# A change to a kernel

A Trainium2 kernel in raw Bass. Each change is traced through the code before it is run; then its result is given, and at the end why.

## The inputs

From the reference program:

~~~python
D_MODEL = 1024
BATCH = 1
SEQ = 512
DEPTH = 2
GRID_W = 64
CTX_LEN = 256
N_MIXERS = 4
Q_BLOCK = 128
ROPE_BASE = 10000.0
EPS = 1e-6
F32 = jnp.float32
MLA_HEADS = 16
MLA_Q_RANK = 384
MLA_KV_RANK = 256
MLA_NOPE = 64
MLA_ROPE = 32
MLA_V = 64
MLA_WIDTH = MLA_HEADS * MLA_V
GLA_HEADS = 4
GLA_DK = D_MODEL // 2
GLA_DV = D_MODEL
GLA_GATE_RANK = 16
GLA_GATE_NORM = 16.0
GLA_CHUNK = 64
GQA_HEADS = 16
GQA_KV_HEADS = 4
GQA_HEAD_DIM = 64
GQA_WIDTH = GQA_HEADS * GQA_HEAD_DIM
SSD_INNER = 2 * D_MODEL
SSD_HEAD_DIM = 64
SSD_HEADS = SSD_INNER // SSD_HEAD_DIM
SSD_GROUPS = 4
SSD_STATE = 128
SSD_CONV = 5
SSD_CHUNK = 64
SSD_XBC = SSD_INNER + 2 * SSD_GROUPS * SSD_STATE
N_EVEN = (DEPTH + 1) // 2
N_ODD = DEPTH // 2
SSM_WIDTH = D_MODEL // 4
SSM_GROUP = 16
SSM_GROUPS = SSM_WIDTH // SSM_GROUP
SSM_STATE = 64
GMLP_WIDTH = D_MODEL - SSM_WIDTH
GMLP_HEAD = 128
GMLP_HEADS = GMLP_WIDTH // GMLP_HEAD
CHUNK = 128
EVEN_IN = SSM_WIDTH + 2 * GMLP_WIDTH
CONV_WIDTH = 3
D_FF = 2816
def setup_inputs(seed=0):
    out = dict(first_inputs(seed))
    for name, value in second_inputs(seed + 1).items():
        if name != "x":
            out[name + "_2"] = value
    return out
def setup_inputs(seed=0):
    import zlib
    import numpy as np
    out = dict(_drawn_inputs(seed))
    spreads = {}
    factors = {'mla_q_norm': 8.0,
     'mla_kv_norm': 8.0,
     'gla_b_gf': 4.978,
     'gla_b_gb': 5.019,
     'gla_o_norm': 3.257,
     's5_b_glu_2': 31.568}
    for name, (base, spread) in spreads.items():
        noise = np.random.default_rng([zlib.crc32(name.encode()), seed]).standard_normal(out[name].shape)
        drawn = base * np.exp(spread * noise) if base else spread * noise
        out[name] = __import__('jax').numpy.asarray(drawn.astype(out[name].dtype))
    for name, factor in factors.items():
        out[name] = (out[name] * factor).astype(out[name].dtype)
    return out
~~~

## The kernel

This version passes the check below. Parts that the changes do not touch are left out, as marked.

~~~python
from contextlib import ExitStack
import numpy as np
import concourse.bass as bass
from concourse import mybir
D, T, TC = 1024, 512, 256
N = T + TC
P = 128
KD = D // P
TX, TCX, TN = T // P, TC // P, N // P
H, NOPE, ROPE, HV = 16, 64, 32, 64
QR, KVR = 384, 256
GH, GK, GV = 4, 128, 256
GATE_NORM = 16.0
LEVELS = [1, 2, 4, 8, 16, 32, 64]
SG = 8
SW = D // 4
GM = 6
# ... lines 18 to 24 left out
BANKS2 = 4
# ... lines 26 to 43 left out
SPLITS += [("mix0", 8), ("gm", 6), ("s5", 2)]
# ... lines 45 to 48 left out
SAT, HAT, _at, _hat = {}, {}, 0, 0
for _n, _w in SPLITS:
    SAT[_n], HAT[_n] = _at, _hat
    _at += _w
    _hat += 0 if _n in LATE else _w
LAT = {n: 8 * i for i, n in enumerate(LATE)}
RESID = ["l0", "l1", "f1", "ev", "f00", "f01", "od", "f10", "f11"]
RAT = {n: 8 * i for i, n in enumerate(RESID)}
PAIRS = H // 2
UNITS = [(2 * p + i, q) for p in range(PAIRS) for q in range(TN) for i in range(2)]
NU = len(UNITS)
def unit_keys(q):
# ... lines 61 to 67 stand in the diff
    return [i for i, at in enumerate(places) if at == l]
class Plan:
    def __init__(self):
        self.index, self.free, self.first, self.count = {}, [], [], []
# ... lines 72 to 84 stand in the diff
                start, weights_n = self.first[self.index[again]], self.count[self.index[again]]
            else:
                weights_n = len(weights)
                for w in weights:
                    if len(self.split) % UT == 0:
                        self.units.append(("split", len(self.split) // UT))
                    self.split.append(w)
            self.first.append(start)
            self.count.append(weights_n)
            for i in range(start, start + weights_n):
                self.last[("split", i // UT)] = len(self.free) - 1
        def ada(layer, j, slots=None):
            for half in range(2):
                self.units.append(("raw", self.ada))
                self.last[("raw", self.ada)] = len(self.free)
                self.ada += 1
            tile(("ada", layer, j), [("arow", 12 * layer + j + 1)], slots=slots)
        def ada_t(layer, j, slots=None):
            tile(("adaT", layer, j), [("mod", 12 * layer + j + 1)], slots=slots)
        def ktiles(name, m, k=KD):
# ... lines 105 to 122 left out
        def queries0(h, slots=None):
            tile(("Q", h), [("q_nope", h + 1), ("q_rope", h + 1)], [("uq", k, h) for k in range(3)], slots=slots)
        def keys0(p, slots=None):
# ... lines 126 to 133 left out
            tile(("S", u), [("p", u + 1)], slots=[u % 2])
# ... lines 135 to 187 left out
        for m in range(8):
            tile(("l1", m), [("resid", RAT["l1"] + m + 1)], ktiles("wout1", m))
        norm("f1")
        norm("mix0")
        for m in range(2):
            tile(("su", m), [("su", m + 1)], ktiles("ein", m))
        for w in range(3):
            for j in SX_AT[w]:
                tile(("sx", j), [("sx", j + 1)])
            wt = [("ein", k, 8 + 2 * w + m) for k in range(KD) for m in range(2)]
# ... lines 198 to 210 stand in the diff
            for f in range(2):
                for j in range(FH):
                    tile(("up", l, f, j), [("conv", 4 * ((2 * l + f) * FH + j + 1))],
                         ktiles(f"up{l}", f * FH + j) + ktiles(f"up{l}", 2 * FH + f * FH + j))
                    if f == j == 0:
                        norm(f"ffn{l}")
                for m in range(8):
                    tile(("dn", l, f, m), [("resid", RAT[f"f{l}{f}"] + m + 1)],
                         [(f"dn{l}", f * FH + k, m) for k in range(FH)])
        ffn(0)
# ... lines 221 to 225 left out
        for m in range(8):
            tile(("od", m), [("resid", RAT["od"] + m + 1)], ktiles("oout", m))
# ... lines 228 to 230 left out
        self.unit_at = {u: i for i, u in enumerate(self.units)}
# ... lines 232 to 240 left out
PLAN = Plan()
class Serial:
    def __init__(self, engine, sem, own):
        self.engine, self.sem, self.own, self.counts = engine, sem, own, {}
    def __call__(self, instruction, name=None):
# ... lines 246 to 251 left out
def build(nc, a):
    fp32, fp22 = mybir.dt.float32, mybir.dt.float32r
    ALU, ACT, AX = mybir.AluOpType, mybir.ActivationFunctionType, mybir.AxisListType
    plan = PLAN
    ctx = ExitStack()
    sems = {}
    def sem(name):
        if name not in sems:
            sems[name] = ctx.enter_context(nc.semaphore("s_" + name))
        return sems[name]
    def sb(name, shape, dt=fp32):
        return ctx.enter_context(nc.sbuf_tensor(name, [P] + shape, dt))
    def place(at, name, shape, dt=fp32):
        scope = ExitStack()
        if at:
            scope.enter_context(nc.sbuf_tensor(f"before_{name}", [P, at], fp32))
        t = scope.enter_context(nc.sbuf_tensor(name, [P] + shape, dt))
        scope.close()
        return t
    with ctx:
# ... lines 272 to 274 left out
        X = sb("X", [KD, T])
# ... lines 276 to 278 left out
        sq = sb("sq", [3, N])
        acc, rstd = sb("acc", [N]), sb("rstd", [N])
# ... lines 281 to 295 left out
        small = place(34816, "small", [3, 8])
        Ahi, Alo = place(20992, "Ahi", [KD, N], fp22), place(27136, "Alo", [KD, N], fp22)
        gR, masks = place(33280, "gR", [N]), place(34048, "masks", [8, P])
        ghi, glo = place(2048, "ghi", [KD, T], fp22), place(6144, "glo", [KD, T], fp22)
        wg = place(10240, "wg", [2, 512])
        gv, S = place(11264, "gv", [TN, GV]), place(12800, "S", [2, 4, GV])
        ex = place(14848, "ex", [2, 2, T])
        gk, bF, nB = (place(16896 + N * i, n, [N]) for i, n in enumerate(["gk", "bF", "nB"]))
        kT = place(19200, "kT", [N])
        gG = place(19968, "gG", [2, T])
        gq, At, Am = (place(T * i, n, [T]) for i, n in enumerate(["gq", "At", "Am"]))
        edge = place(3 * T, "edge", [20])
        Fhi, Flo = place(0, "Fhi", [FH, T], fp22), place(5632, "Flo", [FH, T], fp22)
        cv = place(11264, "cv", [3, 2, T])
        tmp = place(33280, "tmp", [2, 2 * T])
        lB, lC = place(0, "lB", [2, 2, P]), place(512, "lC", [2, SG, 32])
        glw = place(1024, "glw", [2, SW])
        gmw, bs = place(1536, "gmw", [GM, P]), place(2304, "bs", [GM, P])
        U = place(3072, "U", [2, T])
        wS = place(4096, "wS", [TX, 2, SG, P])
        mst = place(12288, "mst", [TX])
# ... lines 317 to 330 stand in the diff
        split_at = []
        @block.sync
        def _(sy):
            ns = {}
            for c, (kind, i) in enumerate(plan.units):
                if c >= RAW:
                    was, j = plan.units[c - RAW]
                    if was == "split":
                        sy.wait_ge(sem("wlo"), j + 1)
                    else:
                        sy.wait_ge(sem("psum"), plan.last[(was, j)] + 1)
                sy.dma_start(raw[:, c % RAW, :], a["units"][c]).then_inc(sem(f"ld{c % RAW}"), 16)
            for k in range(KD):
                sy.wait_ge(sem("out"), k + 1)
                sy.dma_start(a["out"][:, k, :], X[:, k, :]).then_inc(sem("stored"), 16)
            sy.wait_ge(sem("stored"), 16 * KD)
        @block.tensor
        def _(pe):
            at = [0]
            def tile(key):
                n = plan.index[key]
                assert n == at[0], (key, n, at[0])
                at[0] += 1
                if plan.before[n] is not None:
                    for name, value in plan.free[plan.before[n]]:
                        pe.wait_ge(sem(name), value)
                return PS[plan.slot[n]]
            def done(last):
                last.then_inc(sem("psum"), 1)
            seen = [-1]
            def weights(key, i, n=P):
                w = plan.first[plan.index[key]] + i
                s, j = w // UT, w % UT
                if s > seen[0]:
                    pe.wait_ge(sem("wlo"), s + 1)
                    seen[0] = s
                return (x[:, s % CONV, j * P:j * P + n] for x in (whi, wlo))
            def product(out, stat, mov, first, last):
                (sh, sl), (mh, ml) = stat, mov
                nc.tensor.matmul(out, sh, mh, start=first, stop=False)
                nc.tensor.matmul(out, sh, ml, start=False, stop=False)
                return nc.tensor.matmul(out, sl, mh, start=False, stop=last)
            def linear(key, hi, lo, k_at, ready, cols, offset=0, ks=None, col0=0):
                ps = PS[plan.slot[plan.index[key]]]
                ks = ks or list(range(plan.count[plan.index[key]]))
                for i, k in enumerate(ks):
                    if ready is not None:
                        pe.wait_ge(sem("lo"), ready + i)
# ... lines 379 to 438 left out
            pe.wait_ge(sem("lo"), SAT["ckv"] + 2)
# ... lines 440 to 453 left out
                ps = tile(("S", u))
# ... lines 455 to 592 left out
            def s5_in(j):
                ps = tile(("sx", j))
# ... lines 595 to 597 left out
                for i in range(2):
                    last = nc.tensor.matmul(ps[:, i * T:(i + 1) * T], lB[r, j // 4, i, :], U[r, j // 4, :],
                                            start=True, stop=True)
                done(last)
            for m in range(2):
                tile(("su", m))
                done(linear(("su", m), Ahi, Alo, 0, SAT["mix0"] + 1, XO))
            for w in range(3):
                for j in SX_AT[w]:
                    s5_in(j)
                ps = tile(("mv", w))
                for t in range(TX):
                    for k in range(KD):
                        wt = tuple(weights(("mv", w), 2 * k, 2 * P))
                        tok = tuple(x[:, k, t * P:(t + 1) * P] for x in (Ahi, Alo))
                        last = product(ps[:, t * 256:(t + 1) * 256], tok, wt, k == 0, k == KD - 1)
                done(last)
# ... lines 615 to 644 stand in the diff
                for f in range(2):
                    for j in range(FH):
                        tile(("up", l, f, j))
                        for part in range(2):
                            last = linear(("up", l, f, j), *((Ahi, Alo) if l else (Bhi, Blo)), 0, SAT[f"ffn{l}"] + 1, XO, offset=KD * part,
                                          ks=list(range(KD)), col0=T * part)
                        done(last)
                        if f == j == 0:
                            norm(f"ffn{l}")
                    for m in range(8):
                        tile(("dn", l, f, m))
                        done(linear(("dn", l, f, m), Fhi, Flo, 0, SAT[f"act{l}{f}"] + 1, XO))
            ffn(0)
            for m in range(8):
                tile(("ch", m))
                for part in range(2):
                    last = linear(("ch", m), Ahi, Alo, 0, SAT["mix1"] + 1, XO, offset=KD * part,
                                  ks=list(range(KD)), col0=T * part)
                done(last)
# ... lines 664 to 674 left out
        def _(ac):
# ... lines 676 to 680 left out
            ac.dma_start(X[:, :, :], a["xT"]).then_inc(sem("xl"), 16)
            ac.dma_start(CX[:, :, :], a["ctxT"]).then_inc(sem("cl"), 16)
            nc.scalar.preload_act_table_set(LOG_EXP)
            do = Serial(ac, sem, "act")
            converted = [0]
            def convert(n):
                while converted[0] < plan.nsplit:
# ... lines 688 to 697 left out
                    if s >= CONV:
                        ac.wait_ge(sem("psum"), plan.last[("split", s - CONV)] + 1)
                    nc.scalar.activation(whi[:, s % CONV, :], raw[:, c % RAW, :], ACT.Copy).then_inc(sem("whi"), 1)
                    converted[0] += 1
                    split_at.append(n)
            def psum(key):
                n = plan.index[key]
                convert(n - 1)
                ac.wait_ge(sem("psum"), n + 1)
                if key[0] in EAGER:
                    convert(n)
                return PS[plan.slot[n]]
            def act(out, in_, f, bias=None, scale=1.0, sem_name=None, accum=None):
                kw = {} if accum is None else {"accum_out": accum}
                if bias is not None:
                    kw["bias"] = bias
                do(nc.scalar.activation(out, in_, f, scale=scale, **kw), sem_name)
            def squares(name, tiles, waits):
                i = NI[name]
                for k in range(NORMS[i][1]):
# ... lines 718 to 724 left out
                    for src, c0, c1 in tiles(k):
                        act(sq[:, g % 3, c0:c1], src, ACT.Square, sem_name="n_sq")
# ... lines 727 to 736 left out
            def high(dst):
                ac.wait_ge(sem("hf"), split[0] + 1)
                act(dst, hf[:, split[0] % 2, 0:dst.shape[-1]], ACT.Copy, sem_name="hi")
                split[0] += 1
            ac.wait_ge(sem("consts"), 64)
            ac.wait_ge(sem("cz"), 1)
            act(cnd[:, :, 0:2], v_("cond", 0, 16).rearrange("p (k c) -> p k c", c=2), ACT.Silu, sem_name="cnd")
# ... lines 744 to 752 left out
            for m in range(5):
                ps = psum(("c", m))
                act(craw[:, m, :], ps[:, 0:N], ACT.Copy, sem_name="craw")
            squares("cq", lambda k: [(craw[:, k, :], 0, N)], lambda k: [])
            squares("ckv", lambda k: [(craw[:, 3 + k, :], 0, N)], lambda k: [])
            for m in range(8):
                ps = psum(("gate0", m))
                act(gate0[:, m, :], ps[:, 0:N], ACT.Silu, sem_name="gate0")
# ... lines 761 to 770 left out
            ac.dma_start(acc[:, :], a["rope"]).then_inc(sem("rope"), 16)
            psum("kr")
            sc = float(NOPE + ROPE) ** -0.5
            def queries0(h):
                ps = psum(("Q", h))
                r = (slice(0, 64), slice(64, 128))[h % 2]
                act(Q[r, h // 2 % 2, h % 2, :], ps[r, 0:N], ACT.Copy, sem_name="q_nope")
# ... lines 778 to 783 left out
            for t in range(TN):
                ps = psum(("v", t))
                act(V[:, t, :], ps[:, :], ACT.Copy, sem_name="v")
            nc.scalar.preload_act_table_set(LOG_EXP)
            def softmax(u):
                n = P * len(unit_keys(UNITS[u][1]))
                ps = psum(("S", u))
                if u >= 3:
                    ac.wait_ge(sem("psum"), plan.index[("PT", u - 3)] + 1)
# ... lines 793 to 795 left out
            def normalise(u):
                ac.wait_ge(sem("rc"), u + 1)
                n = P * len(unit_keys(UNITS[u][1]))
                act(Pr[:, u % 3, 0:n], Pr[:, u % 3, 0:n], ACT.Copy, None, small[:, 2, u % 8:u % 8 + 1], "pn")
            def pair_high(p):
                ac.wait_ge(sem("og"), TN * p + TN)
                act(Ohi[:, p, :], gate0[:, p, :], ACT.Copy, sem_name="oh")
# ... lines 803 to 828 left out
            act(gR[0:32, :], ps[0:32, 0:N], ACT.Copy, sem_name="gr")
# ... lines 830 to 844 left out
            for h in range(GH):
                ps = psum(("gk", h))
                act(gk[:, :], ps[:, 0:N], ACT.Copy, sem_name="gk")
                for l in range(8):
                    for t in here(GV_AT, l):
                        ps = psum(("gv", h, t))
                        act(gv[:, 2 * t:2 * t + 2, :], ps[:, 0:T].rearrange("p (i v) -> p i v", i=2), ACT.Copy, sem_name="gv")
                    for m in here(GG_AT, l):
                        ps = psum(("gg", h, m))
                        act(gG[:, m, :], ps[:, 0:T], ACT.Copy, sem_name="gg")
# ... lines 855 to 857 left out
                act(edge[:, 10:20], edge[:, 0:10], ACT.Exp, sem_name="kx")
# ... lines 859 to 865 left out
                act(kT[:, :], ps[:, 0:N], ACT.Copy, sem_name="kT")
# ... lines 867 to 869 left out
                act(decayed_kT[1], ps[:, 0:N], ACT.Copy, sem_name="kT")
                act(gG[:, :, :], gG[:, :, :], ACT.Silu, sem_name="gs")
# ... lines 872 to 874 left out
                for m in range(2):
                    ps = psum(("go", h, m))
                    act(ex[:, 1, m, :], ps[:, 0:T], ACT.Copy, sem_name="go")
# ... lines 878 to 886 left out
            for t, n in [(lB, "lB"), (lC, "lC"), (glw, "glw")]:
                ac.dma_start(t[tuple([slice(None)] * len(t.shape))], a[n]).then_inc(sem("s5c"), 16)
            ac.wait_ge(sem("sp_a"), 1)
            act(sp[:, 1, :], v_("log_dt", 0, 8), ACT.Exp, sem_name="sp_b")
            ac.wait_ge(sem("sp_a"), 2)
            act(sp[:, 3, :], sp[:, 2, :], ACT.Exp, sem_name="sp_b")
            ac.wait_ge(sem("sp_a"), 3)
            act(sp[:, 7, :], sp[:, 6, :], ACT.Sin, sem_name="sp_b")
            act(sp[:, 8, :], sp[:, 9, :], ACT.Sin, sem_name="sp_b")
# ... lines 896 to 898 left out
            squares("f1", only, lambda k: [("resid", RAT["l1"] + k + 1)])
            for t, n in [(gmw, "gmw"), (bs, "bs")]:
                ac.dma_start(t[tuple([slice(None)] * len(t.shape))], a[n]).then_inc(sem("evc"), 16)
            root("f1")
            squares("mix0", only, lambda k: [("resid", RAT["f1"] + k + 1)])
            root("mix0")
            for k in range(KD):
                high(Ahi[:, k, 0:T])
            for m in range(2):
                ps = psum(("su", m))
                act(U[:, m, :], ps[:, 0:T], ACT.Copy, sem_name="su")
            for w in range(3):
                for j in SX_AT[w]:
                    psum(("sx", j))
                ps = psum(("mv", w))
                act(mV[:, :, w * 256:(w + 1) * 256], ps[:, :].rearrange("p (t v) -> p t v", t=TX),
                    ACT.Gelu_apprx_tanh, sem_name="mv")
            nc.scalar.preload_act_table_set(LOG_EXP)
            for t in range(TX):
# ... lines 918 to 936 stand in the diff
                i = NI[name]
                def ahead(k):
                    ac.wait_ge(sem("resid"), RAT[before] + k + 1)
                    act(hi[:, k, 0:T], X[:, k, :], ACT.Copy, None, v_(gain, k), "ah")
                    g3 = NK[i] + k - 3
                    j = max(x for x in range(len(NORMS)) if NK[x] <= g3)
# ... lines 943 to 949 stand in the diff
            def ffn(l):
                for f in range(2):
                    for r in range(FH + 2):
                        if r < FH:
                            ps = psum(("up", l, f, r))
                            if f == r == 0:
                                root(f"ffn{l}")
                            j = (2 * l + f) * FH + r
                            if j >= 3:
                                ac.wait_ge(sem("hf"), hf_of(j - 3))
                            ac.wait_ge(sem("scaled"), j + 1)
                            for part in range(2):
                                c = (part * 2 + f) * FH + r
                                act(cv[:, j % 3, part, :], ps[:, part * T:(part + 1) * T], ACT.Identity,
                                    v_(f"ffn_b{l}", c), v_(f"ffn_w{l}", 88 + c), "ca")
                        if 1 <= r <= FH:
                            j = (2 * l + f) * FH + r - 1
                            ac.wait_ge(sem("conv"), 4 * j + 4)
                            act(tmp[:, j % 2, 0:T], cv[:, j % 3, 0, :], ACT.Silu, sem_name="se")
# ... lines 969 to 976 left out
            for r in range(10):
                if r < 8:
# ... lines 979 to 984 left out
                    act(cv[:, r % 3, 0, :], ps[:, 0:T], ACT.Copy, sem_name="oc")
                if 1 <= r <= 8:
                    m = r - 1
                    ac.wait_ge(sem("ch"), m + 1)
                    act(tmp[:, m % 2, 0:T], cv[:, m % 3, 1, :], ACT.Identity, v_("od_b", m), v_("od_w", 16 + m), "oa")
                if r >= 2:
                    high(Fhi[:, r - 2, :])
            feed("ffn1", "ffn_g1", ("od",), "od", Ahi)
            ffn(1)
            for m in range(8):
                psum(("dn", 1, 1, m))
            squares("f2", only, lambda k: [("resid", RAT["f11"] + k + 1)])
            root("f2")
        @block.gpsimd
        def _(po):
            def add(h, l):
# ... lines 1001 to 1020 stand in the diff
                                        ALU.subtract).then_inc(sem("ol"), 1)
            def before_split(n):
                while lowered[0] < PAIRS and n >= plan.index[("PT", 12 * lowered[0] + 16) if lowered[0] < PAIRS - 1 else ("O", PAIRS - 1, TN - 1)]:
# ... lines 1024 to 1037 stand in the diff
                po.wait_ge(sem("whi"), s + 1)
                nc.gpsimd.tensor_tensor(wlo[:, s % CONV, :], raw[:, plan.unit_at[("split", s)] % RAW, :],
                                        whi[:, s % CONV, :].bitcast(fp32), ALU.subtract).then_inc(sem("wlo"), 1)
                if not masked and s * UT >= plan.first[plan.index[("mv", 0)]]:
                    masked = True
                    po.wait_ge(sem("evc"), 16 * 2)
                    nc.gpsimd.affine_select(out=gmw[:, :, :], in_=gmw[:, :, :], compare_op=ALU.is_ge, fill=0.0,
                                            base=0, pattern=[[0, GM], [1, P]], channel_multiplier=-1)\
                        .then_inc(sem("gmw"), 1)
        @block.vector
        def _(ve):
            do = Serial(ve, sem, "dve")
            TTi, TSi, STTi = nc.vector.tensor_tensor, nc.vector.tensor_scalar, nc.vector.scalar_tensor_tensor
            def tt(out, x, y, op, s=None):
                do(TTi(out, x, y, op), s)
            def ts(out, x, s1, s2, op0, op1=None, s=None):
                do(TSi(out, x, s1, s2, op0, op1) if op1 is not None else TSi(out, x, s1, None, op0), s)
            def stt(out, x, sc, y, op0, op1, s=None):
                do(STTi(out, x, sc, y, op0, op1), s)
            def psum(key):
                ve.wait_ge(sem("psum"), plan.index[key] + 1)
                return PS[plan.slot[plan.index[key]]]
            ADD, SUB, MUL, MAX, MIN = ALU.add, ALU.subtract, ALU.mult, ALU.max, ALU.min
            nsq = [0]
            def sums(name):
# ... lines 1063 to 1065 left out
                if i:
                    ve.wait_ge(sem("psum"), plan.index[("ss", NORMS[i - 1][0])] + 1)
                for k in range(1, k_):
                    ve.wait_ge(sem("n_sq"), nsq[0] + per * (k + 1))
# ... lines 1070 to 1074 left out
            def low():
                dst, i = waiting.pop(0)
                hi, lo = dst
                ve.wait_ge(sem("hi"), i + 1)
# ... lines 1079 to 1083 left out
            def queued(hi, lo):
                waiting.append(((hi, lo), made[0]))
                made[0] += 1
            def flush():
                while waiting:
                    low()
            def apply(name, src, gain, hi, lo, n, extra=None):
                i = NI[name]
                ve.wait_ge(sem("n_rs"), 2 * i + 2)
# ... lines 1093 to 1102 left out
            def modulated(name, layer, hi, lo):
                i = NI[name]
                ve.wait_ge(sem("n_rs"), 2 * i + 2)
                for k in range(KD):
                    b = to_split(N)
                    for c, (src, s) in enumerate([(X, slice(0, T)), (CX, slice(T, N))]):
                        tt(b[:, s], src[:, k, :], rstd[:, s], MUL)
                        ts(b[:, s], b[:, s], sc1[:, layer, 2 * k + c:2 * k + c + 1], mod[:, layer, 2 * k + c:2 * k + c + 1],
                           MUL, ADD, s="hf" if c else None)
# ... lines 1112 to 1125 left out
            ve.wait_ge(sem("consts"), 64)
# ... lines 1127 to 1134 left out
            ve.wait_ge(sem("craw"), 5)
# ... lines 1136 to 1144 left out
            ve.wait_ge(sem("rope"), 16)
# ... lines 1146 to 1164 left out
            def inverse(u):
                ve.wait_ge(sem("p"), u + 1)
                do(nc.vector.reciprocal(small[:, 2, u % 8:u % 8 + 1], small[:, 1, u % 8:u % 8 + 1]), "rc")
            def out(p, q):
                ps = psum(("O", p, q))
                g = gate0[:, p, q * P:(q + 1) * P]
                ve.wait_ge(sem("gate0"), p + 1)
# ... lines 1172 to 1179 left out
            for u in range(NU):
# ... lines 1181 to 1189 left out
                ps = psum(("PT", u))
                do(nc.vector.tensor_copy(PT[:, i, 0:n], ps[:, 0:n]), ("pta", "ptb")[i])
                if i:
                    if q in (1, 3) and p + 1 < PAIRS:
                        q_rope(2 * p + 2 + q // 2)
                    if q == 2 and p + 1 < PAIRS:
                        k_odd(p + 1)
                    if q in (0, 4):
                        ada(*more[2 * p + q // 4])
                    if q in (2, 5):
# ... lines 1200 to 1209 stand in the diff
                resid(("l0", m), m, mod[:, 0, 32 + 2 * m:33 + 2 * m])
                ps = psum(("l0", m))
                stt(CX[:, m, :], ps[:, T:N], mod[:, 0, 33 + 2 * m:34 + 2 * m], CX[:, m, :], MUL, ADD, "residc")
            sums("n1")
            modulated("n1", 1, Ahi, Alo)
            def decay(h, d):
                ps = psum((("gf", "gb")[d], h))
                b = (bF, nB)[d]
                ve.wait_ge(sem("g_log"), 6 * h + 3 * d + 1)
                ts(b[:, :], ps[:, 0:N], v_(("b_gf", "b_gb")[d], h), 0.0, ADD, MIN, s="g_min")
                ve.wait_ge(sem("g_log"), 6 * h + 3 * d + 3)
                tt(b[:, :], b[:, :], ex[:, d, :, :].rearrange("p a t -> p (a t)")[:, 0:N], SUB)
                pre = ex[:, 0, :, :].rearrange("p a t -> p (a t)")
                for c in range(5):
                    s = slice(c * P, (c + 1) * P) if c < 4 else slice(T, N)
                    w = s.stop - s.start
                    if d == 0:
                        do(nc.vector.tensor_tensor_scan(b[:, s], ones[:, 0:w], b[:, s], 0.0, MUL, ADD))
                    else:
                        do(nc.vector.tensor_tensor_scan(pre[:, s], ones[:, 0:w], b[:, s], 0.0, MUL, ADD))
# ... lines 1230 to 1232 left out
            for h in range(GH):
                ve.wait_ge(sem("kx"), 11 * h) if h else None
# ... lines 1235 to 1251 left out
                def masked(l):
# ... lines 1253 to 1256 left out
                    if l and h + l > 1:
                        ve.wait_ge(sem("ladd"), 7 * h + l - 1)
                    tt(dst, src, m, MUL, "lev")
                ve.wait_ge(sem("glc"), 32)
                exponents(1)
                masked(0)
                ve.wait_ge(sem("gk"), h + 1)
                for l in range(1, 8):
# ... lines 1265 to 1268 left out
                    ve.wait_ge(sem("lx"), 7 * h + l)
# ... lines 1270 to 1274 left out
                for d in range(2):
                    ve.wait_ge(sem("kx"), 11 * h + 6 + 5 * d)
                    e = ex[:, d, :, :].rearrange("p a t -> p (a t)")
                    tt(e[:, 0:N], e[:, 0:N], gk[:, :], MUL, "kd")
                for j in range(2):
                    ve.wait_ge(sem("qx"), 2 * h + j + 1)
# ... lines 1281 to 1297 left out
                ve.wait_ge(sem("gs"), h + 1)
# ... lines 1299 to 1304 left out
            ve.wait_ge(sem("s5c"), 16 * 3)
            lr, li = col(0), v_("lam_im", 0, 8)
            ts(lr, v_("lam_re", 0, 8), -1e-4, None, MIN, s="sp_a")
            ve.wait_ge(sem("sp_b"), 1)
# ... lines 1309 to 1323 left out
            ve.wait_ge(sem("sp_b"), 4)
# ... lines 1325 to 1350 left out
            do(nc.vector.tensor_copy(lC[:, 0, :, :], t0), "lZ")
# ... lines 1352 to 1356 left out
            for b in LEVELS:
                shape = [P, SG, b]
                cm, sm = (tab[:, i, :, b - 1:b].to_broadcast(shape) for i in range(2))
                cs, sn = (tab[:, i, :, 0:b] for i in range(2))
                t0, t1 = (tmp[:, 0, i * 512:i * 512 + SG * b].rearrange("p (g o) -> p g o", g=SG) for i in range(2))
                tt(t0, cs, cm, MUL)
                tt(t1, sn, sm, MUL)
                tt(tab[:, 0, :, b:2 * b], t0, t1, SUB)
                tt(t0, cs, sm, MUL)
                tt(t1, sn, cm, MUL)
                tt(tab[:, 1, :, b:2 * b], t0, t1, ADD, "tab")
            for m in range(6, 8):
                resid(("l1", m), m, mod[:, 1, 32 + 2 * m:33 + 2 * m])
            do(nc.vector.tensor_copy(step.rearrange("p (g t) -> p g t", g=SG), sp[:, 3, :].rearrange("p (g o) -> p g o", o=1).to_broadcast([P, SG, P])))
            do(nc.vector.memset(step.rearrange("p (g t) -> p g t", g=SG)[:, :, 0], 0.0))
            sums("f1")
            ve.wait_ge(sem("n_rs"), 2 * NI["f1"] + 2)
            for k in range(KD):
                stt(X[:, k, :], X[:, k, :], v_("final_g", k), rstd[:, 0:T], MUL, MUL, "resid")
            ts(small2[:, 0:1], eps1[:, 0:1], 1.0, None, MUL, s="n_use")
# ... lines 1377 to 1407 stand in the diff
                    tt(col(26), gr, ct, MUL)
                    tt(col(27), gi, st_, MUL)
                    tt(col(24), col(26), col(27), SUB)
                    tt(col(26), gi, ct, MUL)
                    tt(col(27), gr, st_, MUL)
                    tt(col(25), col(26), col(27), ADD)
                    for i in range(2):
# ... lines 1415 to 1434 stand in the diff
                b = to_split(T)
                tt(b, e, U[:, c, :], MUL, "hf")
                queued(Ehi[:, c, :], Elo[:, c, :])
            flush()
            def feed(name, gain, end, hi, lo):
                i = NI[name]
                ve.wait_ge(sem("psum"), plan.index[("ss", NORMS[i - 1][0])] + 1)
                def ahead(k):
                    ve.wait_ge(sem("ah"), LAT[name] + k + 1)
                    stt(lo[:, k, 0:T], X[:, k, :], v_(gain, k), hi[:, k, 0:T].bitcast(fp32), MUL, SUB, "lo")
                    if k:
                        ve.wait_ge(sem("n_sq"), nsq[0] + k + 1)
                        g = NK[i] + k
# ... lines 1448 to 1454 stand in the diff
                nsq[0] += 8
            def used():
                ts(small2[:, 0:1], eps1[:, 0:1], 1.0, None, MUL, s="n_use")
            def scaled(ps, name):
                r2 = rstd[:, 0:T].rearrange("p (o t) -> p o t", o=1).to_broadcast([P, 2, T])
                both = ps[:, :].rearrange("p (o t) -> p o t", o=2)
                tt(both, both, r2, MUL, name)
            def ffn(l):
                for f in range(2):
                    for r_ in range(FH + 1):
                        if r_ < FH:
                            ps = psum(("up", l, f, r_))
                            j = (2 * l + f) * FH + r_
                            if f == r_ == 0:
                                ve.wait_ge(sem("n_rs"), 2 * NI[f"ffn{l}"] + 2)
# ... lines 1470 to 1472 left out
                            for part in range(2):
                                ve.wait_ge(sem("ca"), 2 * j + part + 1)
# ... lines 1475 to 1479 left out
                        if r_:
                            j = (2 * l + f) * FH + r_ - 1
                            ve.wait_ge(sem("se"), j + 1)
# ... lines 1483 to 1493 left out
            for r_ in range(9):
                if r_ < 8:
                    ps = psum(("ch", r_))
                    if r_ == 0:
                        ve.wait_ge(sem("n_rs"), 2 * NI["mix1"] + 2)
                    scaled(ps, "squared")
                    ve.wait_ge(sem("oc"), r_ + 1)
                    tt(cv[:, r_ % 3, 1, :], cv[:, r_ % 3, 0, :], ps[:, T:2 * T], MUL, "ch")
                if r_:
# ... lines 1503 to 1505 left out
                    ve.wait_ge(sem("oa"), m + 1)
# ... lines 1507 to 1519 left out
            ve.wait_ge(sem("n_rs"), 2 * NI["f2"] + 2)
# ... lines 1521 to 1548 left out
def _arrays(w):
# ... lines 1550 to 1595 left out
    lB, lC = np.zeros((P, 2, 2, P), np.float32), np.zeros((P, 2, SG, 32), np.float32)
    for j in range(SG):
        for g in range(2):
            for r, (b, c) in enumerate([("s5_b_re_2", "s5_c_re_2"), ("s5_b_im_2", "s5_c_im_2")]):
                at = 32 * (j % 4) + 16 * g
# ... lines 1601 to 1625 left out
~~~

## The check

Each version is built for the chip and then run in the instruction-level simulator with its race detector on. The run must end, and the outputs must be finite and agree with the reference within bounds. A version can fail by a data race, a semaphore race, a deadlock, NaN or inf, wrong values, a read of memory that it has not written, or a refusal by the build. The simulator fills memory that was never written with NaN and refuses most reads of bytes that still belong to an earlier tile. The race detector takes semaphore waits and drains, with what follows from them, as order. Queue order serves between TensorE's matmuls and transposes, except in the row-tile case below; on another engine it does not order a compute instruction's write after an earlier compute instruction's read, whatever the distance. It also counts as data races, when nothing orders them, two engines on one PSUM bank and 32-partition quadrant, reads included; two matmuls from different row tiles of one tiling mode into one bank and quadrant; and two Pool instructions in which different Q7 cores both read or both write the same 16 partitions, the cores being counted from each operand's start partition. A wait on an engine's compute instruction covers its earlier compute instructions. Most reads of SBUF or PSUM bytes last written under another tensor's name are refused, padding included.

## Change 1, to the kernel above

~~~diff
--- before.py
+++ after.py
@@ -61,7 +61,7 @@
     return list(range(TN)) if q < TX else list(range(TX, TN))
 LOG_EXP = "natural_log_exp_and_others"
 GV_AT, GG_AT = [0, 1, 2], [3, 4]
-BACK = 5
+TURN = [4, 5, 6, 7, 0, 1, 2, 3]
 SX_AT = [[0, 1, 2], [3, 4, 5], [6, 7]]
 EV_K = [2, 3, 4, 5, 6, 7, 0, 1]
 def here(places, l):
@@ -72,13 +72,17 @@
         self.split, self.units, self.ada = [], [], 0
         self.last = {}
         self.slot, self.before, self.in_slot, self.turn = [], [], {}, 0
-        def tile(key, free, weights=(), again=None, slots=None):
+        def tile(key, free, weights=(), again=None, slots=None, beside=None):
             self.index[key] = n = len(self.free)
             self.free.append(free)
-            slot = (slots or range(BANKS2))[self.turn % len(slots or range(BANKS2))]
-            self.turn += 1
+            if beside is None:
+                slot = (slots or range(BANKS2))[self.turn % len(slots or range(BANKS2))]
+                self.turn += 1
+                self.before.append(self.in_slot.get(slot))
+            else:
+                slot = self.slot[self.index[beside]]
+                self.before.append(None)
             self.slot.append(slot)
-            self.before.append(self.in_slot.get(slot))
             self.in_slot[slot] = n
             start = len(self.split)
             if again is not None:
@@ -198,13 +202,18 @@
             tile(("mv", w), [("mv", w + 1)], wt)
         for m in range(GM):
             tile(("mu", m), [("mu", m + 1)], ktiles("ein", 2 + m))
-        for m in range(GM):
-            tile(("mg", m), [("mg", m + 1)])
-        for c in range(2):
-            tile(("sy", c), [("sy", c + 1)])
+        for i in range(GM // 2):
+            tile(("mg", i), [("mg", 2 * i + 2)])
+        for c in (1, 0):
+            tile(("sy", c), [("sy", 2 - c)])
+        rows = lambda i, ks: [("eout", k, m) for k in ks for m in (2 * i, 2 * i + 1)]
+        for i in range(2):
+            tile(("eva", i), [], rows(i, EV_K[:2]))
         for c in range(2):
             tile(("glu", c), [("glu", c + 1)])
-        for m in range(8):
+        for i in range(2):
+            tile(("evb", i), [("resid", RAT["ev"] + 2 * i + 2)], rows(i, EV_K[2:]), beside=("eva", i))
+        for m in range(4, 8):
             tile(("ev", m), [("resid", RAT["ev"] + m + 1)],
                  [("eout", k, m) for k in EV_K])
         def ffn(l):
@@ -317,14 +326,20 @@
         mV, mU = place(12544, "mV", [TX, GM * P]), place(15616, "mU", [GM, T])
         tab = place(18688, "tab", [2, SG, P])
         sp = place(20736, "sp", [32, SG])
-        spare = place(20992, "spare", [KD, 2 * P])
+        back_at = [place(23040, "back0", [2, T]), place(24064, "back1", [2, T]), place(20992, "back2", [2, T]),
+                   place(22016, "back3", [2, T])]
         Ehi, Elo = place(25088, "Ehi", [KD, T], fp22), place(29184, "Elo", [KD, T], fp22)
         Bhi, Blo = place(14336, "Bhi", [KD, T], fp22), place(18432, "Blo", [KD, T], fp22)
         step = tmp[:, 0, :]
+        nC = tmp[:, 1, 768:1024].rearrange("p (g o) -> p g o", o=32)
         level_ex = [ex[:, 0, :, :], ex[:, 1, :, :],
                     sq[:, :, :].rearrange("p a t -> p (a t)")[:, 0:2 * T].rearrange("p (i t) -> p i t", i=2)]
         decayed_kT = [kT[:, :], sq[:, 0, :]]
-        wtmp = sq[:, :, :].rearrange("p a t -> p (a t)")[:, 0:2 * T]
+        sq_row = sq[:, :, :].rearrange("p a t -> p (a t)")
+        wtmp = sq_row[:, 0:2 * T]
+        turned = [(b[:, 0, :], b[:, 1, :]) for b in back_at]
+        turned += [(sq_row[:, 0:T], sq_row[:, T:2 * T]), (sq_row[:, 2 * T:3 * T], sq_row[:, 3 * T:4 * T]),
+                   (tmp[:, 0, 0:T], tmp[:, 0, T:2 * T]), (acc[:, 0:T], rstd[:, 0:T])]
         def v_(name, i=0, n=1):
             return vec[:, VAT[name][0] + i:VAT[name][0] + i + n]
         block = ctx.enter_context(nc.Block())
@@ -615,30 +630,47 @@
             for m in range(GM):
                 tile(("mu", m))
                 done(linear(("mu", m), Ahi, Alo, 0, None, XO))
-            for m in range(GM):
-                ps = tile(("mg", m))
+            for i in range(GM // 2):
+                ps = tile(("mg", i))
                 pe.wait_ge(sem("mvn"), TX)
                 pe.wait_ge(sem("gmw"), 1)
-                for t in range(TX):
-                    last = nc.tensor.matmul(ps[:, t * P:(t + 1) * P], mV[:, t, m * P:(m + 1) * P], gmw[:, m, :],
-                                            start=True, stop=True)
+                for m in (2 * i, 2 * i + 1):
+                    for t in range(TX):
+                        o = (m - 2 * i) * T + t * P
+                        last = nc.tensor.matmul(ps[:, o:o + P], mV[:, t, m * P:(m + 1) * P], gmw[:, m, :],
+                                                start=True, stop=True)
                 done(last)
-            for c in range(2):
+            for c in (1, 0):
                 ps = tile(("sy", c))
-                pe.wait_ge(sem("lZ"), 2)
+                pe.wait_ge(sem("lZ"), 3)
                 for j in range(4 * c, 4 * c + 4):
-                    pe.wait_ge(sem("sh" if j < BACK else "shp"), j + 1 if j < BACK else j + 1 - BACK)
+                    pe.wait_ge(sem("sh"), TURN.index(j) + 1)
                     r = slice(32 * (j % 4), 32 * (j % 4) + 32)
-                    for i in range(2):
-                        last = nc.tensor.matmul(ps[r, 0:T], lC[:, i, j, :], wS[:, :, i, j, :], start=i == 0, stop=i == 1)
+                    rs, is_ = turned[j]
+                    nc.tensor.matmul(ps[r, 0:T], lC[:, 0, j, :], wS[:, :, 0, j, :], start=True, stop=False)
+                    nc.tensor.matmul(ps[r, 0:T], lC[:, 1, j, :], rs, start=False, stop=False)
+                    nc.tensor.matmul(ps[r, 0:T], nC[:, j, :], is_, start=False, stop=False)
+                    last = nc.tensor.matmul(ps[r, 0:T], lC[:, 1, j, :], wS[:, :, 1, j, :], start=False, stop=True)
                 done(last)
+            def ev_rows(key, i, ks):
+                ps = tile((key, i))
+                for n, k in enumerate(ks):
+                    pe.wait_ge(sem("lo"), SAT["gm"] + EV_K.index(k) + 1)
+                    for half in range(2):
+                        last = product(ps[:, half * T:(half + 1) * T], tuple(weights((key, i), 2 * n + half)),
+                                       (Ehi[:, k, :], Elo[:, k, :]), k == EV_K[0], k == EV_K[-1])
+                done(last)
+            for i in range(2):
+                ev_rows("eva", i, EV_K[:2])
             for c in range(2):
                 ps = tile(("glu", c))
                 pe.wait_ge(sem("y2"), 2)
                 for k in range(2):
                     last = nc.tensor.matmul(ps[:, 0:T], glw[:, k, c * P:(c + 1) * P], U[:, k, :], start=k == 0, stop=k == 1)
                 done(last)
-            for m in range(8):
+            for i in range(2):
+                ev_rows("evb", i, EV_K[2:])
+            for m in range(4, 8):
                 tile(("ev", m))
                 done(linear(("ev", m), Ehi, Elo, 0, SAT["gm"] + 1, XO, ks=EV_K))
             def ffn(l):
@@ -918,19 +950,26 @@
                 act(hf[:, 0, 0:GM * P], mV[:, t, :], ACT.Square, None, 1.0, "mv_ss", mst[:, t:t + 1])
             act(mst[:, :], mst[:, :], ACT.Ln, eps1[:, 0:1], 1.0 / (GM * P), "mv_ss")
             act(mst[:, :], mst[:, :], ACT.Exp, None, -0.5, "mv_rs")
+            for t in range(TX):
+                act(mV[:, t, :], mV[:, t, :], ACT.Copy, None, mst[:, t:t + 1], "mvn")
             for m in range(GM):
                 ps = psum(("mu", m))
                 act(mU[:, m, :], ps[:, 0:T], ACT.Gelu_apprx_tanh, sem_name="mu")
-            for m in range(GM):
-                psum(("mg", m))
+            for i in range(GM // 2):
+                psum(("mg", i))
+            for m in range(2):
                 high(Ehi[:, 2 + m, :])
-            for c in range(2):
+            for c in (1, 0):
                 psum(("sy", c))
-                ac.wait_ge(sem("sy"), c + 1)
+                ac.wait_ge(sem("sy"), 2 - c)
                 act(U[:, c, :], U[:, c, :], ACT.Gelu_apprx_tanh, sem_name="y2")
+            for m in range(2, 4):
+                high(Ehi[:, 2 + m, :])
             for c in range(2):
                 ps = psum(("glu", c))
                 act(tmp[:, 1, c * T:(c + 1) * T], ps[:, 0:T], ACT.Sigmoid, v_("b_glu", c), 1.0, "glu")
+            for m in range(4, GM):
+                high(Ehi[:, 2 + m, :])
             for c in range(2):
                 high(Ehi[:, c, :])
             def feed(name, gain, end, before, hi):
@@ -943,7 +982,7 @@
                     ac.wait_ge(sem("n_acc"), NA[j] + max(1, g3 - NK[j]))
                     act(sq[:, (g3 + 3) % 3, 0:T], X[:, k, :], ACT.Square, sem_name="n_sq")
                 for m in range(8):
-                    psum((*end, m))
+                    psum(("evb", m // 2) if end[0] == "ev" and m < 4 else (*end, m))
                     if m:
                         ahead(m - 1)
                 ahead(7)
@@ -1001,20 +1040,6 @@
                 po.wait_ge(sem("lev"), 8 * h + l + 1)
                 nc.gpsimd.tensor_tensor(At[:, :], At[:, :], Am[:, :], ALU.add).then_inc(sem("ladd"), 1)
                 po.wait_ge(sem("ladd"), 7 * h + l)
-            def turn_back(j):
-                po.wait_ge(sem("scan"), 1)
-                po.wait_ge(sem("psum"), plan.index[("mu", GM - 1)] + 1)
-                cs, sn = (tab[:, i, j:j + 1, :].to_broadcast([P, TX, P]) for i in range(2))
-                re, im = (wS[:, :, i, j, :] for i in range(2))
-                rc, ic, rs, is_ = (spare[:, i:i + TX, c:c + P] for i in (0, TX) for c in (0, P))
-                for out, x, y, op in [(rc, re, cs, ALU.mult), (rs, re, sn, ALU.mult), (ic, im, cs, ALU.mult),
-                                      (is_, im, sn, ALU.mult), (re, rc, is_, ALU.subtract), (im, ic, rs, ALU.add)]:
-                    last = nc.gpsimd.tensor_tensor(out, x, y, op)
-                    if out is not im:
-                        turned[0] += 1
-                        last.then_inc(sem("turn"), 1)
-                        po.wait_ge(sem("turn"), turned[0])
-                last.then_inc(sem("shp"), 1)
             def pair_low(p):
                 po.wait_ge(sem("oh"), p + 1)
                 nc.gpsimd.tensor_tensor(Olo[:, p, :], gate0[:, p, :], Ohi[:, p, :].bitcast(fp32),
@@ -1024,14 +1049,9 @@
                     pair_low(lowered[0])
                     lowered[0] += 1
             lowered = [0]
-            turned = [0]
             sums = [(plan.index[("lev", h, l)], h, l) for h in range(GH) for l in range(1, 8)]
-            masked = back = False
+            masked = False
             for s in range(plan.nsplit):
-                if not back and split_at[s] > plan.index[("mg", 1)]:
-                    back = True
-                    for j in range(BACK, SG):
-                        turn_back(j)
                 before_split(split_at[s])
                 while sums and sums[0][0] < split_at[s]:
                     add(*sums.pop(0)[1:])
@@ -1200,10 +1220,10 @@
                         ada_t(*more[2 * p + q // 4])
             out(PAIRS - 1, TN - 1)
             scales(1)
-            def resid(key, m, gate=None, n_sem="resid"):
+            def resid(key, m, gate=None, n_sem="resid", at=0):
                 ps = psum(key)
                 if gate is None:
-                    tt(X[:, m, :], ps[:, 0:T], X[:, m, :], ADD, n_sem)
+                    tt(X[:, m, :], ps[:, at:at + T], X[:, m, :], ADD, n_sem)
                 else:
                     stt(X[:, m, :], ps[:, 0:T], gate, X[:, m, :], MUL, ADD, n_sem)
             for m in range(8):
@@ -1377,31 +1397,30 @@
             sums("mix0")
             apply("mix0", lambda k: X[:, k, :], lambda k: v_("mix_g0", k), lambda k: Ahi[:, k, 0:T],
                   lambda k: Alo[:, k, 0:T], T)
-            def rotate(x, j, back):
+            def rotate(x, j):
                 a_, b_ = (y.rearrange("p (i c t) -> p i c t", i=2, t=P) for y in (tmp[:, 1, :], wtmp))
+                re, im = wS[:, :, 0, j, :], wS[:, :, 1, j, :]
+                cs, sn = (tab[:, i, j:j + 1, :].to_broadcast([P, 2 * TX, P]) for i in range(2))
+                flat = lambda y: y.rearrange("p i c t -> p (i c) t")
+                tt(flat(a_), x.rearrange("p (c t) -> p c t", t=P), cs, MUL)
+                tt(flat(b_), x.rearrange("p (c t) -> p c t", t=P), sn, MUL, "sx")
+                tt(re, a_[:, 0], b_[:, 1], ADD)
+                tt(im, a_[:, 1], b_[:, 0], SUB)
+            def turn_back(j):
                 cs, sn = (tab[:, i, j:j + 1, :].to_broadcast([P, TX, P]) for i in range(2))
                 re, im = wS[:, :, 0, j, :], wS[:, :, 1, j, :]
-                if back:
-                    for i, y in enumerate((re, im)):
-                        tt(a_[:, i], y, cs, MUL)
-                        tt(b_[:, i], y, sn, MUL)
-                else:
-                    cs, sn = (tab[:, i, j:j + 1, :].to_broadcast([P, 2 * TX, P]) for i in range(2))
-                    flat = lambda y: y.rearrange("p i c t -> p (i c) t")
-                    tt(flat(a_), x.rearrange("p (c t) -> p c t", t=P), cs, MUL)
-                    tt(flat(b_), x.rearrange("p (c t) -> p c t", t=P), sn, MUL, "sx")
-                tt(re, a_[:, 0], b_[:, 1], SUB if back else ADD)
-                tt(im, a_[:, 1], b_[:, 0], ADD if back else SUB, "sh" if back else None)
+                rs, is_ = (y.rearrange("p (c t) -> p c t", t=P) for y in turned[j])
+                tt(rs, re, sn, MUL)
+                tt(is_, im, sn, MUL)
+                tt(re, re, cs, MUL)
+                tt(im, im, cs, MUL, "sh")
             for j in range(SG):
-                rotate(psum(("sx", j))[:, :], j, False)
+                rotate(psum(("sx", j))[:, :], j)
+            ts(nC, lC[:, 0, :, :], -1.0, None, MUL, s="lZ")
             for c in range(TX):
                 for i in range(2):
                     x = wS[:, c, i, :, :].rearrange("p g t -> p (g t)")
-                    do(nc.vector.tensor_tensor_scan(x, step, x, 0.0, MUL, ADD), "scan" if c == TX - 1 and i else None)
-                if c == 1:
-                    ve.wait_ge(sem("mv_rs"), 1)
-                    for t in range(TX):
-                        ts(mV[:, t, :], mV[:, t, :], mst[:, t:t + 1], None, MUL, s="mvn")
+                    do(nc.vector.tensor_tensor_scan(x, step, x, 0.0, MUL, ADD))
                 if c < TX - 1:
                     gr, gi = (wS[:, c, i, :, P - 1] for i in range(2))
                     ct, st_ = (tab[:, i, :, P - 1] for i in range(2))
@@ -1415,20 +1434,29 @@
                         first = wS[:, c + 1, i, :, 0]
                         tt(col(26), col(24 + i), col(3), MUL)
                         tt(first, first, col(26), ADD)
-            for j in range(BACK):
-                rotate(None, j, True)
-            for m in range(GM):
-                ps = psum(("mg", m))
+            for j in TURN:
+                if j == 0:
+                    psum(("mu", GM - 1))
+                turn_back(j)
+            def gate_row(m):
+                ps = psum(("mg", m // 2))
                 v4 = lambda y: y.rearrange("p (c t) -> p c t", c=4)
-                stt(v4(tmp[:, 1, 0:T]), v4(ps[:, 0:T]), v_("v_g", m), bs[:, m:m + 1, :].to_broadcast([P, 4, P]), MUL, ADD, "mg")
+                o = m % 2 * T
+                stt(v4(tmp[:, 1, 0:T]), v4(ps[:, o:o + T]), v_("v_g", m), bs[:, m:m + 1, :].to_broadcast([P, 4, P]),
+                    MUL, ADD, "mg")
                 ve.wait_ge(sem("mu"), m + 1)
                 b = to_split(T)
                 tt(b, tmp[:, 1, 0:T], mU[:, m, :], MUL, "hf")
                 queued(Ehi[:, 2 + m, :], Elo[:, 2 + m, :])
+            for m in range(2):
+                gate_row(m)
             flush()
-            for c in range(2):
+            for c in (1, 0):
                 ps = psum(("sy", c))
                 stt(U[:, c, :], U[:, c, :], v_("s5_d", c), ps[:, 0:T], MUL, ADD, "sy")
+            for m in range(2, GM):
+                gate_row(m)
+            flush()
             for c in range(2):
                 ve.wait_ge(sem("glu"), c + 1)
                 e = tmp[:, 1, c * T:(c + 1) * T]
@@ -1448,7 +1476,10 @@
                         first = sq[:, (g - 1) % 3, 0:T] if k == 1 else acc[:, 0:T]
                         tt(acc[:, 0:T], first, sq[:, g % 3, 0:T], ADD, "n_acc")
                 for m in range(8):
-                    resid((*end, m), m)
+                    if end[0] == "ev" and m < 4:
+                        resid(("evb", m // 2), m, at=m % 2 * T)
+                    else:
+                        resid((*end, m), m)
                     if m:
                         ahead(m - 1)
                 ahead(7)
~~~

### Trace

1. The hunks, in the diff's order:
   - `TURN` replaces `BACK`.
   - Plan `tile` gains `beside`, which reuses a slot with no turn and no `before`.
   - `mg` becomes 3 two-bank tiles, `sy` runs as (1,0), and `eva`, `evb` replace `ev` 0..3.
   - `spare` becomes `back0..3`. `nC`, `sq_row` and `turned` are new views of `tmp`, `sq`, `acc`, `rstd` and, in `turned`, of `back0..3` too.
   - PE: paired `mg`, four `sy` matmuls per j, split `ev` rows.
   - ACT: the `mvn` scaling moves here, and the `high` calls spread around `sy` and `glu`.
   - `feed` takes `evb` keys.
   - Pool loses `turn_back`.
   - `resid` gains `at`.
   - DVE: `turn_back` covers all j, and `gate_row` is split into rows 0–1, `sy`, rows 2–5.

2. PSUM slots. Let mg0 take slot a (4 slots). Then mg1=a+1, mg2=a+2, sy1=a+3, sy0=a, eva0=a+1, eva1=a+2, glu0=a+3, glu1=a. evb0 and evb1 reuse a+1 and a+2, and ev4=a+1.
   - sy1 waits `mu` 6, sy0 waits `mg` 2, eva0 waits `mg` 4, eva1 waits `mg` 6.
   - glu0 waits `sy` 1 and glu1 waits `sy` 2, matching `("sy", 2 - c)`.
   - ev4 waits evb0's `resid` +2, because `in_slot` was updated.
   - No tile lands on a+1 or a+2 between eva and evb, so the empty free list of eva does no harm.

3. Accumulation in eva/evb. `start` is true only for k=2 and `stop` only for k=1. Each half is its own 2 KiB bank. The Trainium skill's PSUM page says a start clears that bank's bits only, and neither glu tile shares those banks. Weight `2*n + half` matches `rows`, which lists m=2i, 2i+1 within each k. The sums come out complete.

4. Space. `back2` 20992–22016, `back3` 22016–23040, `back0` 23040–24064, `back1` 24064–25088. Then Ehi begins at 25088. `sp` ends at 20736+256=20992. The back buffers lie over Ahi, which the `mu` matmuls read. In `TURN`, j=4..7 use sq, sq, tmp and acc/rstd. Before j=0 `psum(("mu", GM - 1))` waits, so Ahi is finished. `sq_row` has 2304 columns and 4T=2048, which fits.

5. `turned` names. Are they written before PE reads them? `turn_back` writes rs and is_, then `sh` is raised on `im`. PE waits `TURN.index(j) + 1`: 1..4 for j=4..7, 5..8 for j=0..3. `step` is `tmp[:, 0, :]`, overwritten by `turned[6]` only after the scans on the same DVE `do` chain. Serial's body is left out, and the finding below does not depend on it. `nC` sits at `tmp[:, 1, 768:1024]`, written after the last rotate, and covered by `lZ` 3 if two increments precede it (one is in unseen lines).

6. Signs. re·cs − im·sn comes from lC0·wS0 + nC·is_. The imaginary part, re·sn + im·cs, comes from lC1·rs + lC1·wS1. This is the old result. `ps[r, 0:T]` uses K=128, so there is one row tile, and each j has its own quadrant.

7. `mvn`. ACT scales mV by `mst[:, t]` with Copy and a pointer scale, as `normalise` does, raising `mvn` four times. PE waits `TX`=4. The removed DVE wait on `mv_rs` served only the moved code, since mst now stays on ACT.

8. Deadlock question around `gate_row`. DVE does rows 0,1 and flushes; ACT does high rows 0,1 after the mg tiles. DVE then does `sy` 1 and 2, ACT raises `y2`, then high rows 2,3. Rows 4,5 on DVE need only those `hi` events if hf is two deep. The second flush needs high rows 4,5, which follow glu on ACT. glu0 needs eva1, which needs `mg` 6, raised by row 5's `stt` before the flush. The chain moves, so no cycle is visible in the printed lines.

9. The moved `high` calls: what did they order? Row m on DVE does `stt(v4(tmp[:, 1, 0:T]), ..., "mg")`, then `ve.wait_ge(sem("mu"), m + 1)`, `to_split(T)`, and then `tt(b, tmp[:, 1, 0:T], mU[:, m, :], MUL, "hf")`, which reads the same bytes. ACT later writes them with `act(tmp[:, 1, c * T:(c + 1) * T], ps[:, 0:T], ACT.Sigmoid, ...)` at c=0. Before the change, all six `high` calls, each waiting `hf`, stood ahead of the Sigmoid. So row 5's read was ordered ahead of it.

10. Edges into the c=0 Sigmoid now.
    - ACT has waited `hf` only through row 3; rows 4,5 come after glu.
    - `psum(("glu", 0))` brings in PE's history: eva1's `mg` 6, `lo` for rows 0,1, `y2` 2, `sy` 1.
    - `mg` 6 is raised by row 5's `stt`, which stands before row 5's `tt`. A wait on it covers the `stt` and earlier DVE work, but not the following `tt`.
    - `wlo` reaches PE from Pool, which waits `whi` there and never row 5's `hf`.
    - The visible waits in `convert` are on `psum`, for earlier tiles; part of `convert` is left out.

    Nothing printed puts row 5's `tt` before the Sigmoid. Both touch `tmp[:, 1, 0:512]` on all partitions, one reading on DVE, the other writing on ACT. The eva1 matmuls merely make the gap likely in time; elapsed time is not an order. The overview page says engines run in parallel and synchronize only through semaphores.

11. Remaining places. The c=1 Sigmoid overwrites `nC` after `psum` of both sy tiles, and no DVE row reads columns 512–1023. Blo overlays tab, sp, back2 and part of back3 in `feed`, after DVE waited `sy`. sq and acc are rewritten in `feed` after the sy matmuls. `resid(..., at=m % 2 * T)` selects the correct half. These are ordered.

12. Weighing. The slot plan, values and progress hold in the printed lines. The fault is the unordered pair of row 5's read of `tmp[:, 1, 0:T]` on DVE and the first glu Sigmoid's write on ACT. It is missing from the semaphore graph on every schedule, so the race detector is expected to report it even where timing leaves the values right. The forecast is a data race.

Verdict before the run: it fails with a data race (chance of passing: 7 in 100).

### Result

The version failed with a data race.

~~~text
RaceCondition: Single-core race (core 0)
WRITE(tmp) without proper synchronization with prior op READ(tmp) which is DVE instruction #1175, but this WRITE is only synchronized with DVE instructions through #1173.
Prior Instruction I-20067 : DVE TensorTensor wait:S[s_lo]>=41 out=[dt.float32@hf_set:[[1536, 128], [1, 512]]] in=[dt.float32@tmp_set+1024:[[2048, 128], [1, 512]], dt.float32@mU_set+2560:[[3072, 128], [1, 512]]] op=AluOpType.mult  update:S[s_hf]++1
Current Instruction I-14913 : ACT Activation wait:S[s_psum]>=478 out=[dt.float32@tmp_set+1024:[[2048, 128], [1, 512]]] in=[dt.float32@ps1_set:[[1024, 128], [1, 512]], dt.float32@vec_set+233:[[625, 128], [1, 1]], 1, 0] func=ActivationFunctionType.Sigmoid  update:S[s_glu]++1
~~~

## Trying a fix

Steps 9 and 10 found it: #1175 is row 5's multiply (`mU_set+2560`, `s_lo` 41), and the ACT write is the first glu Sigmoid, whose `s_psum` 478 reaches only #1173. It needs row 5's `hf`: the fourth `high` leaves `split[0]` two below that count.

~~~diff
--- before.py
+++ after.py
@@ -968,4 +968,5 @@
             for c in range(2):
                 ps = psum(("glu", c))
+                ac.wait_ge(sem("hf"), split[0] + GM - 4)
                 act(tmp[:, 1, c * T:(c + 1) * T], ps[:, 0:T], ACT.Sigmoid, v_("b_glu", c), 1.0, "glu")
             for m in range(4, GM):
~~~

The wait counts rows 4 and 5, so row 5's multiply completes before either Sigmoid writes `tmp`. The new risk is a deadlock: row 5 needs `s_lo` 41, likely rows 0 to 3, whose `high` calls precede the wait, and its `mg` and `mu` inputs do not need glu. The next `hf` increment comes after `glu`, hence after the wait. A second race that the first one hid is the main remaining doubt. Chance of passing: 87 in 100.

The patched version passed the check.

The run confirms that waiting for row 5's `hf` closes the reported race and brings no deadlock in the simulator; the patched version was not run on a chip. The patch cures the fault. It gives up the overlap of the c=0 Sigmoid, and of the ACT work behind it, with the DVE work from row 5's `stt` to the end of its multiply, which is where the race lay; at c=1 the same wait is already met. The order of the `high` calls stays as changed. Moving both `high` calls ahead of glu would also order the pair, but undoes that part. The forecast's "likely" for `s_lo` 41 rests on left-out lines.

## Why change 1 failed

The deciding rule is the check's, and the overview page of the Trainium skill agrees: engines synchronize only through semaphores, and unsynced access is a real hazard. Before the change, the six `high` calls, each waiting `hf`, stood ahead of the Sigmoid and protected the row it overwrites. A chip could therefore read Sigmoid values as row 5's gate; how often the timing allows it is not run.

The trace in hindsight. The forecast before the run was right, by the right cause. Steps 9 and 10 decided it and hold; the message's last synchronized instruction fits the `mg` edge that step 10 named, though it does not name `mg`. The slots, the `TURN` counts and the columns 20992 to 25088 recount as written. Step 5 rested on an unprinted `lZ` increment and Serial's left-out body, step 8 on hf being two deep, step 10 on partly unseen `convert` lines. The result settles the `convert` doubt for this pair. The patched version, which adds only a wait on `hf`, also settles step 8's deadlock question and step 5's count in the simulator. The trace named no second fault, and the run of the patched version showed none.

To carry over. When calls that wait on another engine are moved past a later write on the same engine, check which reads of reused scratch those waits had covered. A wait reached through an increment on an earlier instruction of the reading engine does not cover the read after it.
